# A change to a kernel

A Trainium2 kernel in raw Bass. Each change is traced through the code before it is run; then its result is given, and at the end why.

## The inputs

From the reference program:

~~~python
D_MODEL = 1024
BATCH = 1
SEQ = 1024
DEPTH = 1
CHUNK = 64
A_HEADS = 8
A_KV_HEADS = 2
A_HEAD_DIM = 64
A_GROUP = A_HEADS // A_KV_HEADS
A_WINDOW = 128
A_WIN_CHUNKS = A_WINDOW // CHUNK
A_KEYS = A_WIN_CHUNKS * CHUNK
B_HEADS = 4
B_HEAD_DIM = 128
CONV_WIDTH = 4
PEER_HEADS = 8
N_KEYS = 128
N_EXPERTS = N_KEYS * N_KEYS
PEER_QUERY_DIM = 256
PEER_TOPK = 16
PEER_TOKEN_BLOCK = 128
LN_EPS = 1e-5
NORM_EPS = 1e-6
DN_ALPHA = (2 * DEPTH) ** 0.25
DN_BETA = (8 * DEPTH) ** -0.25
A_Q_W = A_HEADS * A_HEAD_DIM
A_KV_W = A_KV_HEADS * A_HEAD_DIM
B_W = B_HEADS * B_HEAD_DIM
MIX_WIDTH = A_Q_W + B_W
IN_WIDTHS = (A_Q_W, A_KV_W, A_KV_W, 3 * B_W, B_W, B_HEADS, B_HEADS)
IN_PROJ_W = sum(IN_WIDTHS)
IN_SPLITS = tuple(int(s) for s in np.cumsum(IN_WIDTHS)[:-1])
kernel_name = 'hybrid_swa_gdn_peer_deepnorm'
_drawn_inputs = setup_inputs
def setup_inputs(seed: int = 0) -> dict:
    key = jax.random.key(seed)
    ks = jax.random.split(key, 20)
    f32 = jnp.float32
    L = DEPTH
    nrm = jax.random.normal
    x = nrm(ks[0], (BATCH, SEQ, D_MODEL), f32)
    ln_in_g = 1.0 + 0.02 * nrm(ks[1], (D_MODEL,), f32)
    ln_in_b = 0.02 * nrm(ks[2], (D_MODEL,), f32)
    col_scale = np.concatenate([np.ones(A_Q_W + A_KV_W), np.full(A_KV_W, DN_BETA),
                                np.ones(2 * B_W), np.full(B_W, DN_BETA),
                                np.ones(B_W + 2 * B_HEADS)]).astype(np.float32)
    w_in = nrm(ks[3], (L, D_MODEL, IN_PROJ_W), f32) * (D_MODEL ** -0.5) * jnp.asarray(col_scale)
    conv_w = nrm(ks[4], (L, CONV_WIDTH, 3 * B_W), f32) * (CONV_WIDTH ** -0.5)
    a_sinks = nrm(ks[5], (L, A_HEADS), f32)
    b_a_log = jnp.log(jax.random.uniform(ks[6], (L, B_HEADS), f32, minval=1.0, maxval=16.0))
    dt = jnp.exp(jax.random.uniform(ks[7], (L, B_HEADS), f32, minval=math.log(1e-3), maxval=math.log(1e-1)))
    b_dt_bias = dt + jnp.log(-jnp.expm1(-dt))
    b_norm_w = 1.0 + 0.02 * nrm(ks[8], (L, B_HEAD_DIM), f32)
    w_out = nrm(ks[9], (L, MIX_WIDTH, D_MODEL), f32) * (MIX_WIDTH ** -0.5) * DN_BETA
    ln1_g = 1.0 + 0.02 * nrm(ks[10], (L, D_MODEL), f32)
    ln1_b = 0.02 * nrm(ks[11], (L, D_MODEL), f32)
    w_query = nrm(ks[12], (L, D_MODEL, PEER_HEADS * PEER_QUERY_DIM), f32) * (D_MODEL ** -0.5)
    sub_keys = nrm(ks[13], (L, PEER_HEADS, 2, N_KEYS, PEER_QUERY_DIM // 2), f32) * ((PEER_QUERY_DIM // 2) ** -0.5)
    expert_u = nrm(ks[14], (L, N_EXPERTS, D_MODEL), f32) * (D_MODEL ** -0.5)
    expert_v = nrm(ks[15], (L, N_EXPERTS, D_MODEL), f32) * DN_BETA
    ln2_g = 1.0 + 0.02 * nrm(ks[16], (L, D_MODEL), f32)
    ln2_b = 0.02 * nrm(ks[17], (L, D_MODEL), f32)
    return {'x': x, 'ln_in_g': ln_in_g, 'ln_in_b': ln_in_b, 'w_in': w_in, 'conv_w': conv_w,
            'a_sinks': a_sinks, 'b_a_log': b_a_log, 'b_dt_bias': b_dt_bias, 'b_norm_w': b_norm_w,
            'w_out': w_out, 'ln1_g': ln1_g, 'ln1_b': ln1_b, 'w_query': w_query, 'sub_keys': sub_keys,
            'expert_u': expert_u, 'expert_v': expert_v, 'ln2_g': ln2_g, 'ln2_b': ln2_b}
def setup_inputs(seed=0):
    import zlib
    import numpy as np
    out = dict(_drawn_inputs(seed))
    spreads = {}
    factors = {'a_sinks': 4.608, 'b_norm_w': 3.216, 'ln2_g': 2.858, 'ln2_b': 2.874}
    for name, (base, spread) in spreads.items():
        noise = np.random.default_rng([zlib.crc32(name.encode()), seed]).standard_normal(out[name].shape)
        drawn = base * np.exp(spread * noise) if base else spread * noise
        out[name] = __import__('jax').numpy.asarray(drawn.astype(out[name].dtype))
    for name, factor in factors.items():
        out[name] = (out[name] * factor).astype(out[name].dtype)
    return out
~~~

## The kernel

This version passes the check below. Parts that the changes do not touch are left out, as marked.

~~~python
import concourse.bass as bass
from concourse import mybir
from collections import namedtuple
from contextlib import ExitStack
import numpy as np
P = 128
S = 1024
D = 1024
T = S // P
KD = D // P
CHUNK = 64
AH, AKV, AD = 8, 2, 64
BH, BD = 4, 128
TAPS = 4
PH, NK, TOPK = 8, 128, 16
SLOTS = PH * TOPK
NCQ = AH * AD // P
NCONV = 3 * BH
NZ = BH
IN_W = 2824
AV, CONV0, Z0 = NCQ, NCQ + 1, NCQ + 1 + NCONV
NPROJ = Z0 + NZ
PAIR_ROWS = [(0, 1, 16, 0), (1, 2, 8, 16), (2, 3, 5, 24), (3, 4, 4, 29), (4, 5, 3, 33), (5, 8, 2, 36), (8, 16, 1, 42)]
NCAND = 50
FIRST_ROWS = [(0, 1, 8, 0), (1, 2, 4, 8), (2, 4, 2, 12), (4, 8, 1, 16)]
NFIRST = 20
LEAST = -3.0e38
NU = 8
NV = 8
NSTEP = P // 4
HEADS_UP = 31
NPIECE = 50
USEG = 32
VSEG = 16
VECTOR_AT = [0, 2, 5, 8, 11, 14, 17, 19, 21, 23, 25, 27, 30, 31, 34, 36, 38, 40, 42, 43, 46, 48, 50] + [52] * 8 + [
    64, 65, 66, 67, 68, 69, 70, 72, 73, 74, 75, 76, 77, 78, 79, 80, 81, 82, 83]
TENSOR_AT = [0, 2, 5, 8, 11, 14, 17, 19, 21, 23, 25, 27, 30, 31, 33, 36, 39, 40, 42, 43, 46, 48, 50,
             51, 52, 53, 54, 55, 56, 57, 58] + VECTOR_AT[31:49] + [88]
SCALAR_AT = [1, 2, 6, 8, 11, 14, 17, 19, 21, 23, 25, 27, 30, 31, 34, 37, 38, 40, 42, 43, 46, 48, 50] + VECTOR_AT[23:]
TENSOR_AT[35], TENSOR_AT[48], TENSOR_AT[49], SCALAR_AT[39] = 70, 88, 89, 76
def phase(numbers, halves):
    return dict(zip(numbers, halves))
def tensor_phase(vector, **more):
    at = {n: half + half % 2 for n, half in vector.items() if n < 23}
    at.update({int(n[1:]): half for n, half in more.items()})
    return at
def route_phase(first, per_half):
    return {f"n{23 + i}": first + i // per_half for i in range(8)}
EARLY_MIX = phase(range(7), [69, 71, 76, 79, 79, 84, 85])
EARLY_MIX_PE = phase(range(7), [70, 70, 82, 84, 90, 92, 94])
EARLY_MIX_ACT = phase(range(7), [70, 72, 83, 84, 90, 92, 94])
LATE_MIX = phase(list(range(7, 23)) + list(range(31, 37)),
                 [1, 2, 4, 5, 7, 8, 10, 11, 12, 13, 15, 15, 16, 17, 18, 20, 25, 26, 27, 28, 29, 30])
LATE_MIX_PE = tensor_phase(LATE_MIX, **route_phase(21, 2), n35=31)
NEXT_MIX = phase(list(range(23)) + list(range(31, 37)),
                 [31, 33, 34, 35, 36, 37, 38, 39, 40, 41, 43, 44, 45, 46, 47, 48, 49, 51, 51, 53, 55, 56, 57,
                  61, 61, 63, 63, 63, 63])
NEXT_MIX_PE = tensor_phase(NEXT_MIX, **route_phase(59, 2))
FIRST_TAIL = phase(range(37, 50), [33, 34, 38, 40, 42, 44, 46, 48, 50, 52, 54, 60, 61])
FIRST_TAIL_PE = {48: 60, 49: 62}
MIX = phase(list(range(23)) + list(range(31, 37)),
            [7, 9, 11, 13, 15, 17, 19, 21, 23, 25, 27, 29, 31, 33, 35, 36, 37, 39, 39, 41, 43, 45, 47,
             53, 55, 57, 59, 61, 63])
MIX_PE = tensor_phase(MIX, **route_phase(49, 1))
TAIL = phase(range(37, 50), [1, 3, 10, 14, 18, 20, 22, 26, 28, 30, 32, 50, 52])
TAIL_PE = {48: 51, 49: 54}
FOLD_SLOT, FOLDS = 1, 2
SUM_AT, ROWS_AT = 4, 6
CONVS = range(6, 18)
NCHUNK = 22
PARTS = [(0, 256), (256, 384), (640, 384)]
LATER = list(CONVS) + [c for c in range(NCHUNK) if c not in CONVS]
LOADS = list(range(NCHUNK)) + LATER
UNITS = [(c, c, 0) for c in range(NCHUNK)] + [(NCHUNK + i, c, p) for i, c in enumerate(LATER) for p in (1, 2)]
AHEAD = 2
BESIDE = [1] * 23 + [0] * 8 + [1] * 11 + [0] * 8
for _n in (1, 2, 10, 13, 14, 15, 20, 21):
    BESIDE[_n] += 1
ARENA = 8192
LN_EPS = 1e-5
NORM_EPS = 1e-6
ALPHA = 2.0 ** 0.25
NEG = -1.0e30
FAR = 1.0e30
CONST_COLS = {}
_at = 0
for _name, _n in (("ident", P), ("upto", P), ("after", P), ("decay_mask", P), ("ones", 1), ("chunk_of", 2),
                  ("level", 6 * P), ("ident_a", P), ("dist", 192), ("iota50", 50), ("iota_first", NFIRST)):
# ... lines 89 to 130 left out
def build(nc, consts, x, ln_in_g, ln_in_b, w_in, conv_w, a_sinks, b_a_log, b_dt_bias, b_norm_w, w_out,
# ... lines 132 to 135 left out
    with ctx:
# ... lines 137 to 139 left out
        def sem(name):
            return scope[0].enter_context(nc.semaphore(name))
        s_dve = sem("s_dve")
        s_act = sem("s_act")
# ... lines 144 to 150 left out
        proj_dram = nc.dram_tensor("proj_dram", (P, NPROJ, S), fp32).ap()
        h_dram = nc.dram_tensor("h_dram", (T, P, D), fp32).ap()
        ak_dram = nc.dram_tensor("ak_dram", (P, CHUNK + S), fp32).ap()
        gates = sb("gates", [P, 2, T, BH])
# ... lines 155 to 187 left out
        nl = sb("nl", [P, T * BH], c=a)[:, :]
# ... lines 189 to 192 left out
        hb = sb("hb", [P, 2, BH], c=a)
        gt = sb("gt", [P, 6, T * BH], c=a)
# ... lines 195 to 225 left out
        def load_weights(act, load):
            for at, src in columns_of(load):
                act.dma_start(wbuf[:, load % 4, :, at:at + src.shape[2]], src).then_inc(p_w[load % 4], 16)
# ... lines 229 to 241 left out
        def act_store(act, v):
# ... lines 243 to 246 left out
            dst = ak_dram[:, CHUNK + lo:CHUNK + lo + n] if c == NCQ else proj_dram[:, c - (c > NCQ), lo:lo + n]
            act.dma_start(dst, obuf[:, v % 2, 0:n]).then_inc(p_stored[v % 2], 16)
        def act_first(act, v):
# ... lines 250 to 256 left out
            if c in CONVS:
                i = c - CONVS[0] + (TAPS - 1) * NCONV
                nc.scalar.activation(ybuf[:, u, 0:n], unit_ps[u][:, past:past + n], ACT.Copy,
                                     scale=cw[:, i:i + 1]).then_inc(p_tap0[u], 1)
# ... lines 261 to 265 left out
            else:
# ... lines 267 to 269 left out
                nc.scalar.activation(obuf[:, u, 0:n], ybuf[:, u, 0:n], ACT.Copy, scale=cw[:, NTAP:NTAP + 1]).then_inc(s_act, 1)
# ... lines 271 to 283 left out
        def dve_unit(dve, v):
# ... lines 285 to 291 left out
            for back in range(1, TAPS):
# ... lines 293 to 295 left out
                nc.vector.scalar_tensor_tensor(y, ps, cw[:, i:i + 1], y, ALU.mult, ALU.add).then_inc(s_dve, 1)
# ... lines 297 to 300 left out
        with nc.Block() as block:
# ... lines 302 to 343 left out
            def _(dve):
# ... lines 345 to 356 left out
                def tile_factor(u):
                    dve.wait_ge(s_root, 1)
                    dve.sem_inc(s_root, -1)
                    nc.vector.tensor_scalar(st[:, u, 15:16], st[:, u, 12:13], st[:, u, 14:15], -1.0,
                                            ALU.mult, ALU.mult).then_inc(s_stats[u], 1)
                def tile_affine(u):
                    dve.wait_ge(s_norm[u], 1)
                    dve.sem_inc(s_norm[u], -1)
                    nc.vector.tensor_tensor(xin[:, u, :], xin[:, u, :], bc[:, 0:D], ALU.mult).then_inc(s_dve, 1)
# ... lines 366 to 387 left out
                tok = banks[2][:, 0:8 * T].rearrange("p (t g h) -> p t g h", g=2, h=BH)
                g4 = lambda i: gt[:, i, :].rearrange("p (t h) -> p t h", h=BH)
                nc.vector.tensor_tensor(g4(0), tok[:, :, 0, :], hb[:, 0, :].unsqueeze(1).to_broadcast([P, T, BH]),
# ... lines 391 to 393 left out
                nc.vector.scalar_tensor_tensor(gt[:, 1, :], gt[:, 0, :], -1.0, gt[:, 0, :], ALU.mult, ALU.min).then_inc(s_dve, 1)
# ... lines 395 to 415 left out
                nc.vector.tensor_tensor(nl, nl, gt[:, 4, :], ALU.mult).then_inc(s_dve, 1)
                dve.wait_ge(s_dve, 1)
                dve.sem_inc(s_dve, -1)
                nc.vector.tensor_tensor(nl, nl, gt[:, 1, :], ALU.mult).then_inc(s_dve, 1)
# ... lines 420 to 424 left out
                nc.vector.tensor_scalar(hb[:, 1, :], hb[:, 1, :], -1.0, None, ALU.mult).then_inc(s_dve, 1)
                dve.wait_ge(s_dve, 1)
                dve.sem_inc(s_dve, -1)
                nc.vector.tensor_tensor(gates[:, 0, :, :], g4(0), hb[:, 1, :].unsqueeze(1).to_broadcast([P, T, BH]),
                                        ALU.mult).then_inc(s_dve, 1)
# ... lines 430 to 434 left out
                nc.vector.reciprocal(gates[:, 1, :, :].rearrange("p t h -> p (t h)"), gt[:, 2, :]).then_inc(s_dve, 1)
# ... lines 436 to 480 left out
            def _(act):
# ... lines 482 to 488 left out
                def normalize(u):
                    act.wait_ge(s_stats[u], 1)
                    act.sem_inc(s_stats[u], -1)
                    nc.scalar.activation(xin[:, u, :], xin[:, u, :], ACT.Identity, bias=st[:, u, 15:16],
                                         scale=st[:, u, 14:15]).then_inc(s_norm[u], 1)
# ... lines 494 to 521 left out
                nc.scalar.activation(gt[:, 2, :], gt[:, 2, :], ACT.Exp, scale=-1.0).then_inc(s_act, 1)
# ... lines 523 to 525 left out
                nc.scalar.activation(gt[:, 3, :], gt[:, 1, :], ACT.Copy, bias=1.0).then_inc(s_act, 1)
# ... lines 527 to 561 left out
        qk_tok = view(0, 12, P)
        ML = view(0, 2, BH, P)
        wo = [view(0, D), view(3584, D)]
        vnew = view(1024, BH, P)
        qk_ch = view(1536, 12, P)
        kdec, kbe, vb = view(3072, BH, P), view(3584, BH, P), view(4096, BH, P)
        sq = view(4608, 8, P)
        wk = view(4608, 2 * BH, P)
        gU, bI = view(5632, BH, P), view(6144, BH, P)
        yT = view(5632, KD, P)
        DT = view(6656, BH, P)
        on = view(6656, BH, P)
        MT, intraT = view(7168, BH, P), view(7680, BH, P)
# ... lines 575 to 598 left out
        St = sb("St", [P, BH, P], c=b)
        pre = sb("pre", [P, D], c=b)
        pr = pre[:, :].rearrange("p (h n) -> p h n", n=256)
        sc = pr[:, :, CHUNK:CHUNK + 192]
        prT = pre[:, :].rearrange("p (i n) -> p i n", n=P)
        h1n = sb("h1n", [P, D], c=b)
        h1c = sb("h1c", [P, D], c=b)
        sink = sb("sink", [P, 2, AH], c=b)
        lnr = sb("lnr", [4 * KD, P], c=b)
        stb = sb("stb", [P, 16], c=b)
        eidx_n = sb("eidx_n", [P, SLOTS], u32, c=b)
        eidxT_n = sb("eidxT_n", [P, P], u32, c=b)
        egate_n = sb("egate_n", [P, SLOTS], c=b)
        egate = sb("egate", [P, SLOTS], c=b)
        eidx = sb("eidx", [P, 2, SLOTS], u32, c=b)
        eidxT = sb("eidxT", [P, 2, P], u32, c=b)
        dots = sb("dots", [P, 2, SLOTS], c=b)
        actT = sb("actT", [P, P], c=b)
        gl = actT
        turned_query = V[:, 4, :].rearrange("p (b k n) -> p b k n", b=2, n=P)
        st2 = stb
        b0 = banks[0]
        g = [banks[1][:, 0:512], banks[1][:, 512:1024], banks[2][:, 0:512], banks[2][:, 512:1024]]
        acc_ps = banks[3]
        heads = lambda a: a.rearrange("p (h n) -> p h n", h=BH)
        flat = lambda a: a.rearrange("p a n -> p (a n)")
        SS, RS, EG = sml[:, 0:8], sml[:, 8:16], sml[:, 16:32]
        CO = sml[:, 32:52].rearrange("p (c h) -> p c h", h=BH)
        NG4, SO = sml[:, 52:56], sml[:, 56:60]
        e_gc, e_rest, e_last = EG[:, 0:4], EG[:, 4:8], EG[:, 8:16]
        MX, SE, DEN, RD = att[:, 0:8], att[:, 8:16], att[:, 16:24], att[:, 24:32]
        b_raw = sem("b_raw")
        b_raw_free = sem("b_raw_free")
        b_load = sem("b_load")
        b_h1n_free = sem("b_h1n_free")
        b_wo_last = sem("b_wo_last")
        b_wo0 = sem("b_wo0")
        b_wo1 = sem("b_wo1")
        b_wo_free0 = sem("b_wo_free0")
        b_wo_free1 = sem("b_wo_free1")
        b_pre_in = sem("b_pre_in")
        b_pr_free = sem("b_pr_free")
        b_pr_done = sem("b_pr_done")
        b_tok_raw = sem("b_tok_raw")
        b_squared = sem("b_squared")
        b_root_in = sem("b_root_in")
        b_root = sem("b_root")
# ... lines 646 to 651 stand in the diff
        b_gexp = sem("b_gexp")
        b_arg = sem("b_arg")
        b_decayed = sem("b_decayed")
        b_kk = sem("b_kk")
        b_lvM = sem("b_lvM")
        b_lvP0 = sem("b_lvP0")
        b_lvP = sem("b_lvP")
        b_lvPs = sem("b_lvPs")
        b_lvQ = sem("b_lvQ")
        b_lvX = sem("b_lvX")
        b_wk_ps = sem("b_wk_ps")
        b_wk_done = sem("b_wk_done")
        b_vps = sem("b_vps")
        b_vnew = sem("b_vnew")
        b_o_ds = sem("b_o_ds")
        b_o_done = sem("b_o_done")
        b_osq = sem("b_osq")
        b_state = sem("b_state")
        b_on_ready = sem("b_on_ready")
        b_onT_ps = sem("b_onT_ps")
        b_yT_b = sem("b_yT_b")
        b_osq_in = sem("b_osq_in")
        b_sc_ps = sem("b_sc_ps")
        b_sc_s = sem("b_sc_s")
        b_pexp = sem("b_pexp")
        b_exp_s = sem("b_exp_s")
        b_prT_ps = sem("b_prT_ps")
        b_prT_done = sem("b_prT_done")
        b_pv = sem("b_pv")
        b_pv_read = sem("b_pv_read")
        b_ya = sem("b_ya")
        b_yaT_ps = sem("b_yaT_ps")
        b_yT_a = sem("b_yT_a")
        b_mix_ps = sem("b_mix_ps")
        b_rows_ps = sem("b_rows_ps")
        b_lroot_in = sem("b_lroot_in")
        b_lroot = sem("b_lroot")
        b_norm_in = sem("b_norm_in")
        b_normed = sem("b_normed")
        b_h1 = sem("b_h1")
        b_h1T_ps = sem("b_h1T_ps")
        b_h1T = sem("b_h1T")
        b_scores = sem("b_scores")
        b_scores_read = sem("b_scores_read")
        b_soft = sem("b_soft")
        b_exped = sem("b_exped")
        b_fex = sem("b_fex")
# ... lines 699 to 740 left out
        def bc3(a, n=P):
            return a.unsqueeze(2).to_broadcast([a.shape[0], a.shape[1], n])
        def per_head(a):
            return a.unsqueeze(1).to_broadcast([P, BH, P])
# ... lines 745 to 757 left out
        with nc.Block() as block:
# ... lines 759 to 879 left out
            def _(pe):
                def level(l):
# ... lines 882 to 886 left out
                    for h in range(BH):
# ... lines 888 to 895 left out
                    for h in range(BH):
# ... lines 897 to 920 left out
                def chunk_values(c):
                    lo = 64 * c
                    for h in range(BH):
                        last = nc.tensor.matmul(g[2][lo:lo + 64, h * P:(h + 1) * P], wk[:, BH + h, lo:lo + 64], St[:, h, :],
                                                start=True, stop=True)
                    last.then_inc(b_vps, 1)
                def chunk_output(c):
# ... lines 928 to 930 left out
                    for h in range(BH):
# ... lines 932 to 935 left out
                    for h in range(BH):
                        last = nc.tensor.matmul(g[0][:, h * P:(h + 1) * P], kdec[lo:lo + 64, h, :], vnew[lo:lo + 64, h, :],
# ... lines 938 to 950 left out
                            last.then_inc((b_wo_free1 if k % 2 else b_wo_free0), 1)
                def norm_rows(r, s_ready):
                    for i in range(2):
                        for c in range(KD):
                            j = (r + i) * KD + c
                            last = nc.tensor.matmul(banks[1 + i][:, c * P:(c + 1) * P],
                                                    ident[0:4 * KD, j:j + 1].to_broadcast([4 * KD, P]),
                                                    lnr[:, :], start=True, stop=True)
                    last.then_inc(s_ready, 1)
                def queries(q):
                    for i in range(2 * q, 2 * q + 2):
                        o = banks[1 + i // 8][:, (i % 8) * P:(i % 8 + 1) * P]
                        for k in range(KD):
                            last = nc.tensor.matmul(o, wq[:, k, i * P:(i + 1) * P], h1T[:, k, :], start=k == 0, stop=k == KD - 1)
                    if q % 4 == 3:
                        last.then_inc(b_q_ps, 1)
                def sub_scores(half, s_ready):
                    for hp in range(8 * half, 8 * half + 8):
                        last = nc.tensor.matmul(banks[1 + half][:, (hp % 8) * P:(hp % 8 + 1) * P], qT[:, hp, :],
                                                turned_keys[:, hp, :], start=True, stop=True)
                    last.then_inc(s_ready, 1)
                def route(i, from_dram):
                    half, group = i % 2, i // 2
                    o = banks[1 + group // 2][:, 512 * (group % 2):512 * (group % 2) + 512]
                    if from_dram and i == 1:
                        pe.wait_ge(w_in, 16)
                        pe.sem_inc(w_in, -16)
                    for k in range(4 * half, 4 * half + 4):
                        w = w_part if from_dram and k == KD - 1 else wq[:, k, :]
                        last = nc.tensor.matmul(o, h1T[:, k, :], w[:, 512 * group:512 * group + 512], start=k == 0, stop=k == KD - 1)
                    if i in (3, 7):
                        last.then_inc(b_scores, 1)
                def piece(n, t, folded=True):
                    if n == 0:
                        pe.wait_ge(b_raw, 32)
                        pe.sem_inc(b_raw, -32)
                        for i in range(8):
                            nc.tensor.transpose(banks[1][:, i * P:(i + 1) * P], raw[:, CONV0 + i, :], ident)
                        for i in range(4):
                            last = nc.tensor.transpose(g[2][:, i * P:(i + 1) * P], raw[:, CONV0 + 8 + i, :], ident)
                        gate = gates[:, 0, t, :]
                        nc.tensor.matmul(g[3][:, 0:4], const("upto"), gate, start=True, stop=True)
                        nc.tensor.matmul(g[3][:, 4:8], const("after"), gate, start=True, stop=True)
                        for c in range(2):
                            nc.tensor.matmul(g[3][:, 8 + 4 * c:12 + 4 * c], const("chunk_of")[:, c:c + 1].to_broadcast([P, P]), gate,
                                             start=True, stop=True)
# ... lines 997 to 1004 stand in the diff
                            last = nc.tensor.transpose(g[2][:, i * P:(i + 1) * P], qk_tok[:, 8 + i, :], ident)
                        last.then_inc(b_tokT, 1)
                        pe.wait_ge(b_gu, 1)
                        pe.sem_inc(b_gu, -1)
                        nc.tensor.matmul(g[3], const("ones").to_broadcast([P, P]), gU, start=True, stop=False)
                        nc.tensor.matmul(g[3], const("upto"), bc3(NG4), start=False, stop=False)
                        nc.tensor.matmul(g[3], ident, per_head(const("decay_mask")), start=False, stop=True).then_inc(b_arg, 1)
                        turn_probs()
                    elif n == 3:
                        pe.wait_ge(b_qkch, 1)
                        pe.sem_inc(b_qkch, -1)
                        for h in range(BH):
                            nc.tensor.matmul(g[0][:, h * P:(h + 1) * P], qk_ch[:, 8 + h, :], qk_ch[:, 8 + h, :], start=True, stop=True)
                            nc.tensor.matmul(g[1][:, h * P:(h + 1) * P], qk_ch[:, 8 + h, :], qk_ch[:, h, :], start=True, stop=True)
                        nc.tensor.matmul(g[2], const("after"), bI, start=True, stop=True).then_inc(b_kk, 1)
                        values(0)
                    elif n == 4:
                        pe.wait_ge(b_pv_read, 1)
                        pe.sem_inc(b_pv_read, -1)
                        scores(1)
                        level(0)
                    elif n == 5:
                        level(1)
                    elif n == 6:
                        level(2)
                        turn_probs()
                    elif n == 7:
                        level(3)
                        values(1)
                    elif n == 8:
                        level(4)
                    elif n == 9:
                        level(5)
                    elif n == 10:
                        pe.wait_ge(b_lvX, 1)
                        pe.sem_inc(b_lvX, -1)
                        for h in range(BH):
                            nc.tensor.matmul(g[0][:, h * P:(h + 1) * P], XT[:, h, :], vb[:, h, :], start=True, stop=True)
                            last = nc.tensor.matmul(g[1][:, h * P:(h + 1) * P], kbe[:, h, :], XT[:, h, :], start=True, stop=True)
                        last.then_inc(b_wk_ps, 1)
                        pe.wait_ge(b_ya, 1)
                        pe.sem_inc(b_ya, -1)
                        for i in range(4):
                            last = nc.tensor.transpose(b0[:, 512 + i * P:512 + (i + 1) * P], ytok[:, i * P:(i + 1) * P], ident)
                        last.then_inc(b_yaT_ps, 1)
                        pe.wait_ge(b_wk_done, 1)
# ... lines 1051 to 1239 left out
                    segment(t + 2, 2)
                segment(T - 2, 1)
                segment(T - 1, 0)
                seed()
                norm_rows(2, t_ln)
                for i in range(NSTEP):
                    weighted(T - 1, i, True)
                boundary_rows()
                norm_rows(2, t_ln)
                boundary_rows()
            @block.scalar
            def _(act):
                def probs(hh):
                    act.wait_ge(b_sc_s, 1)
                    act.sem_inc(b_sc_s, -1)
                    for i in range(4):
                        h = 4 * hh + i
                        nc.scalar.activation(pr[:, i, CHUNK:CHUNK + 192], sc[:, i, :], ACT.Exp, bias=MX[:, h:h + 1],
                                             scale=float(AD) ** -0.5, accum_out=DEN[:, h:h + 1]).then_inc(s_act, 1)
                    act.wait_ge(s_act, 4)
                    act.sem_inc(s_act, -4)
                    act.sem_inc(b_pexp, 1)
                    nc.scalar.activation(SE[:, 4 * hh:4 * hh + 4], SE[:, 4 * hh:4 * hh + 4], ACT.Exp).then_inc(s_act, 1)
                    act.wait_ge(s_act, 1)
                    act.sem_inc(s_act, -1)
                    act.sem_inc(b_exp_s, 1)
                def turned():
                    act.wait_ge(b_prT_ps, 1)
                    act.sem_inc(b_prT_ps, -1)
                    nc.scalar.copy(flat(prT), b0[:, :]).then_inc(b_prT_done, 1)
                def level():
                    act.wait_ge(b_lvP, 1)
                    act.sem_inc(b_lvP, -1)
                    nc.scalar.copy(flat(Pm), g[0]).then_inc(b_lvPs, 1)
                def piece(n, t, folded=True):
                    if n == 0:
                        act.wait_ge(b_tok_raw, 1)
                        act.sem_inc(b_tok_raw, -1)
                        nc.scalar.activation(flat(sq), banks[1][:, :], ACT.Square).then_inc(b_squared, 1)
                        nc.scalar.activation(EG, g[3][:, 0:16], ACT.Exp).then_inc(s_act, 1)
                        nc.scalar.copy(vtok[:, 0, :], g[3][:, 128:256]).then_inc(s_act, 1)
                        act.wait_ge(s_act, 2)
                        act.sem_inc(s_act, -2)
                        act.sem_inc(b_gexp, 1)
                    elif n == 1:
                        act.wait_ge(b_root_in, 1)
                        act.sem_inc(b_root_in, -1)
# ... lines 1287 to 1292 stand in the diff
                        nc.scalar.copy(flat(qk_ch[:, 8:12, :]), g[2]).then_inc(s_act, 1)
                        act.wait_ge(s_act, 2)
                        act.sem_inc(s_act, -2)
                        act.sem_inc(b_qkch, 1)
                        act.wait_ge(b_arg, 1)
                        act.sem_inc(b_arg, -1)
                        nc.scalar.activation(flat(DT), g[3], ACT.Exp).then_inc(b_decayed, 1)
                        turned()
                    elif n == 5:
                        level()
                        probs(1)
                    elif n == 6:
                        level()
                        turned()
                    elif n in (7, 8, 9):
                        level()
                    elif n == 10:
                        act.wait_ge(b_wk_ps, 1)
                        act.sem_inc(b_wk_ps, -1)
                        act.sem_inc(b_wo_free0, 1)
                        act.sem_inc(b_wo_free1, 1)
                        nc.scalar.copy(flat(wk), banks[1][:, :]).then_inc(b_wk_done, 1)
                        act.wait_ge(b_yaT_ps, 1)
                        act.sem_inc(b_yaT_ps, -1)
                        nc.scalar.copy(flat(yT[:, 0:4, :]), b0[:, 512:1024]).then_inc(b_yT_a, 1)
                    elif n == 14:
                        act.wait_ge(b_osq_in, 1)
                        act.sem_inc(b_osq_in, -1)
                        nc.scalar.activation(flat(on), g[3], ACT.Square).then_inc(b_osq, 1)
                    elif n == 15:
                        act.wait_ge(b_oroot_in, 1)
                        act.sem_inc(b_oroot_in, -1)
                        nc.scalar.activation(SO, SO, ACT.Sqrt).then_inc(b_oroot, 1)
                    elif n == 20:
                        act.wait_ge(b_lroot_in, 1)
                        act.sem_inc(b_lroot_in, -1)
                        nc.scalar.activation(stb[:, 14:15], stb[:, 14:15], ACT.Sqrt).then_inc(b_lroot, 1)
                    elif n == 21:
                        act.wait_ge(b_norm_in, 1)
                        act.sem_inc(b_norm_in, -1)
                        nc.scalar.activation(pre[:, :], pre[:, :], ACT.Identity, bias=stb[:, 15:16], scale=stb[:, 14:15]).then_inc(b_normed, 1)
                    elif n == 22:
                        act.wait_ge(b_h1T_ps, 1)
                        act.sem_inc(b_h1T_ps, -1)
                        nc.scalar.copy(flat(h1T), b0[:, :]).then_inc(b_h1T, 1)
                    elif n == 26 and not folded:
# ... lines 1339 to 1397 left out
                def norm():
                    act.wait_ge(t_norm_in, 1)
                    act.sem_inc(t_norm_in, -1)
                    nc.scalar.activation(pre[:, :], pre[:, :], ACT.Identity, bias=st2[:, 15:16], scale=st2[:, 14:15]).then_inc(t_normed, 1)
# ... lines 1402 to 1436 left out
                for s in range(USEG):
                    at(SCALAR_AT, 2 * s, 1)
                    at(SCALAR_AT, 2 * s + 1, 1)
# ... lines 1440 to 1452 left out
                for s in range(VSEG):
                    if s in (4, 8, 12):
                        fill(1 + s // 4)
                    for half in (2 * (USEG + s), 2 * (USEG + s) + 1):
                        at(SCALAR_AT, half, 1)
# ... lines 1458 to 1486 left out
            def _(dve):
                def soften(hh, t):
                    dve.wait_ge(b_sc_ps, 1)
                    dve.sem_inc(b_sc_ps, -1)
                    for i in range(4):
                        nc.vector.scalar_tensor_tensor(sc[:, i, :], const("dist"), -float(AD) ** 0.5 * 2.0 ** -(4 * hh + i + 1),
                                                       b0[:, 256 * i:256 * i + 192], ALU.mult, ALU.add).then_inc(s_dve, 1)
# ... lines 1494 to 1506 left out
                    nc.vector.tensor_scalar(mx, mx, -float(AD) ** -0.5, None, ALU.mult).then_inc(s_dve, 1)
# ... lines 1508 to 1517 left out
                def divide(hh):
# ... lines 1519 to 1529 left out
                    nc.vector.tensor_tensor(ytok[:, 256 * hh:256 * hh + 256].rearrange("p (h d) -> p h d", d=AD),
                                            b0[:, 0:256].rearrange("p (h d) -> p h d", d=AD), bc3(r, AD), ALU.mult).then_inc(s_dve, 1)
                    dve.wait_ge(s_dve, 1)
                    dve.sem_inc(s_dve, -1)
                def mask(l):
                    nc.vector.tensor_tensor(ML[:, l % 2, :, :], MT, per_head(const("level")[:, l * P:(l + 1) * P]), ALU.mult).then_inc(s_dve, 1)
# ... lines 1536 to 1538 left out
                def grow(l):
                    if l == 0:
                        dve.wait_ge(b_lvP0, 1)
                        dve.sem_inc(b_lvP0, -1)
                        nc.vector.tensor_tensor(X, per_head(ident), heads(g[0]), ALU.subtract).then_inc(s_dve, 1)
# ... lines 1544 to 1546 left out
                    else:
                        dve.wait_ge(b_lvQ, 1)
                        dve.sem_inc(b_lvQ, -1)
                        nc.vector.tensor_tensor(XT, XT, heads(g[2]), ALU.subtract).then_inc(s_dve, 1)
                        if l < 5:
                            nc.vector.tensor_tensor(X, X, heads(g[1]), ALU.subtract).then_inc(s_dve, 1)
# ... lines 1553 to 1555 left out
                def new_values(c):
# ... lines 1557 to 1559 left out
                    nc.vector.tensor_tensor(vnew[lo:lo + 64, :, :], wk[lo:lo + 64, 0:BH, :], heads(g[2])[lo:lo + 64],
                                            ALU.subtract).then_inc(b_vnew, 1)
                def new_state(c):
                    nc.vector.tensor_tensor(St[:, :, :], St[:, :, :], bc3(e_last[:, 4 * c:4 * c + 4]), ALU.mult).then_inc(s_dve, 1)
                    dve.wait_ge(s_dve, 1)
                    dve.sem_inc(s_dve, -1)
                    nc.vector.tensor_tensor(St[:, :, :], St[:, :, :], heads(g[0]), ALU.add).then_inc(s_dve, 1)
# ... lines 1567 to 1580 left out
                def norm_factors(st, s_root, s_norm_in):
# ... lines 1582 to 1586 left out
                    nc.vector.tensor_scalar(st[:, 15:16], st[:, 12:13], st[:, 14:15], -1.0, ALU.mult, ALU.mult).then_inc(s_dve, 1)
# ... lines 1588 to 1593 left out
                    dve.wait_ge(s_dve, h1 - h0)
                    dve.sem_inc(s_dve, -(h1 - h0))
                    for h in range(h0, h1):
                        nc.vector.match_replace(values(h), order[:, h, 0:8], values(h), LEAST).then_inc(s_dve, 1)
                    dve.wait_ge(s_dve, h1 - h0)
                    dve.sem_inc(s_dve, -(h1 - h0))
                score = lambda hp: banks[1 + hp // 8][:, (hp % 8) * P:(hp % 8 + 1) * P]
                def piece(n, t):
                    beta = gates[:, 1, t, :]
                    top, itop, ftop, cand, cid, best, ibest, fbest, fex, den, eq, first, eq_first = lists_for(t)
                    if n == 0:
                        nc.vector.tensor_tensor(gU, per_head(const("upto")), bc3(gates[:, 0, t, :]), ALU.mult).then_inc(s_dve, 1)
                        nc.vector.tensor_tensor(bI, per_head(ident), bc3(beta), ALU.mult).then_inc(s_dve, 1)
                        nc.vector.tensor_scalar(NG4, gates[:, 0, t, :], -1.0, None, ALU.mult).then_inc(s_dve, 1)
                        dve.wait_ge(s_dve, 3)
                        dve.sem_inc(s_dve, -3)
                        dve.sem_inc(b_gu, 1)
                    elif n == 1:
                        dve.wait_ge(b_squared, 1)
                        dve.sem_inc(b_squared, -1)
                        nc.vector.reduce_sum(SS, sq, AX.X).then_inc(s_dve, 1)
                        dve.wait_ge(s_dve, 1)
                        dve.sem_inc(s_dve, -1)
                        nc.vector.tensor_scalar(SS, SS, NORM_EPS, None, ALU.add).then_inc(s_dve, 1)
                        dve.wait_ge(s_dve, 1)
                        dve.sem_inc(s_dve, -1)
                        dve.sem_inc(b_root_in, 1)
                        dve.wait_ge(b_pr_free, 1)
                        dve.sem_inc(b_pr_free, -1)
                        pad()
                        soften(0, t)
                    elif n == 2:
                        dve.wait_ge(b_root, 1)
                        dve.sem_inc(b_root, -1)
                        dve.wait_ge(b_gexp, 1)
                        dve.sem_inc(b_gexp, -1)
                        nc.vector.reciprocal(RS, RS).then_inc(s_dve, 1)
                        dve.wait_ge(s_dve, 1)
                        dve.sem_inc(s_dve, -1)
                        nc.vector.tensor_scalar(CO[:, 0, :], RS[:, 0:4], float(BD) ** -0.5, None, ALU.mult).then_inc(s_dve, 1)
                        nc.vector.tensor_copy(CO[:, 2, :], RS[:, 4:8]).then_inc(s_dve, 1)
                        nc.vector.tensor_tensor(CO[:, 3, :], RS[:, 4:8], e_rest, ALU.mult).then_inc(s_dve, 1)
                        nc.vector.tensor_tensor(CO[:, 4, :], RS[:, 4:8], e_gc, ALU.mult).then_inc(s_dve, 1)
                        dve.wait_ge(s_dve, 4)
                        dve.sem_inc(s_dve, -4)
                        nc.vector.tensor_tensor(CO[:, 1, :], CO[:, 0, :], e_gc, ALU.mult).then_inc(s_dve, 1)
# ... lines 1640 to 1651 stand in the diff
                        dve.sem_inc(b_pv_read, 1)
                        pad()
                        dve.wait_ge(b_decayed, 1)
                        dve.sem_inc(b_decayed, -1)
                        dve.wait_ge(b_kk, 1)
                        dve.sem_inc(b_kk, -1)
                        nc.vector.tensor_tensor(MT, DT, heads(g[2]), ALU.mult).then_inc(s_dve, 1)
                        dve.wait_ge(s_dve, 1)
                        dve.sem_inc(s_dve, -1)
                        nc.vector.tensor_tensor(MT, MT, heads(g[0]), ALU.mult).then_inc(s_dve, 1)
                        dve.wait_ge(s_dve, 1)
                        dve.sem_inc(s_dve, -1)
                        nc.vector.tensor_tensor(intraT, DT, heads(g[1]), ALU.mult).then_inc(s_dve, 1)
                        dve.wait_ge(s_dve, 1)
                        dve.sem_inc(s_dve, -1)
                        mask(0)
                        mask(1)
                    elif n == 5:
                        grow(0)
                        soften(1, t)
                    elif n in (6, 7, 8, 9):
                        grow(n - 5)
                        mask(n - 4)
                    elif n == 10:
                        grow(5)
                        divide(1)
                        dve.sem_inc(b_ya, 1)
                        dve.sem_inc(b_pr_done, 1)
                    elif n == 11:
                        new_values(0)
                    elif n == 12:
                        dve.wait_ge(b_o_ds, 1)
                        dve.sem_inc(b_o_ds, -1)
                        new_state(0)
                        dve.sem_inc(b_state, 1)
                    elif n == 13:
                        new_values(1)
                    elif n == 14:
                        dve.wait_ge(b_o_ds, 1)
                        dve.sem_inc(b_o_ds, -1)
                        dve.sem_inc(b_osq_in, 1)
                        if streamed(t):
                            dve.sem_inc(w_free, 1)
                        new_state(1)
                        nc.vector.tensor_copy(vtok[:, 1, :], vtok[:, 0, :]).then_inc(s_dve, 1)
                        dve.wait_ge(s_dve, 1)
                        dve.sem_inc(s_dve, -1)
                    elif n == 15:
# ... lines 1700 to 1704 left out
                        nc.vector.tensor_scalar(SO, SO, 1.0 / BD, NORM_EPS, ALU.mult, ALU.add).then_inc(s_dve, 1)
# ... lines 1706 to 1708 left out
                    elif n == 16:
# ... lines 1710 to 1714 left out
                        nc.vector.tensor_tensor(on, heads(g[3]), bc3(SO), ALU.mult).then_inc(b_on_ready, 1)
                    elif n == 17:
                        dve.wait_ge(b_onT_ps, 1)
                        dve.sem_inc(b_onT_ps, -1)
                        nc.vector.tensor_tensor(yT[:, 4:8, :], zt, heads(g[1]), ALU.mult).then_inc(s_dve, 1)
# ... lines 1720 to 1724 left out
                    elif n == 20:
# ... lines 1726 to 1729 left out
                        nc.vector.scalar_tensor_tensor(pre[:, :], pre[:, :], ALPHA, b0[:, :], ALU.mult, ALU.add).then_inc(s_dve, 1)
# ... lines 1731 to 1735 left out
                    elif n == 22:
# ... lines 1737 to 1740 left out
                        nc.vector.tensor_tensor(pre[:, :], pre[:, :], banks[1][:, :], ALU.mult).then_inc(s_dve, 1)
# ... lines 1742 to 1777 left out
                    elif n == 37:
# ... lines 1779 to 1781 left out
                        nc.vector.tensor_scalar(ftop[:, :, 0, :], ftop[:, :, 0, :], float(NK), None, ALU.mult).then_inc(s_dve, 1)
# ... lines 1783 to 1785 left out
                        for dst, src, table in ((cand, tv, PAIR_ROWS), (cid, ftop, PAIR_ROWS), (first, ftop, FIRST_ROWS)):
                            for i0, i1, w, at in table:
                                o = dst[:, :, at:at + (i1 - i0) * w].rearrange("p h (i j) -> p h i j", j=w)
                                nc.vector.tensor_tensor(o, src[:, :, 0, i0:i1].unsqueeze(3).to_broadcast([P, PH, i1 - i0, w]),
                                                        src[:, :, 1, 0:w].unsqueeze(2).to_broadcast([P, PH, i1 - i0, w]),
# ... lines 1791 to 1818 left out
                    elif 40 <= n <= 47:
# ... lines 1820 to 1827 left out
                        for rank, width, places, hits, ids in halves:
                            nc.vector.tensor_tensor(hits, hits, ids[:, h, :].unsqueeze(1).to_broadcast([P, 8, width]),
                                                    ALU.mult).then_inc(s_dve, 1)
# ... lines 1831 to 1838 left out
                    elif n == 48:
# ... lines 1840 to 1850 left out
                        nc.vector.tensor_tensor(egate_n[:, :].rearrange("p (h k) -> p h k", h=PH), best,
                                                den[:, 1, :].unsqueeze(2).to_broadcast([P, PH, TOPK]), ALU.mult).then_inc(s_dve, 1)
# ... lines 1853 to 1862 left out
                def dot(t, c, rows=h1c[:, :]):
                    dve.wait_ge(g_u[c % NU], u_arrived(t, c))
                    ins = nc.vector.tensor_tensor_reduce(out=U[:, c % NU, :], in0=U[:, c % NU, :], in1=rows, scale=1.0,
                                                         scalar=0.0, op0=ALU.mult, op1=ALU.add, accum_out=dots[:, 0, c:c + 1])
# ... lines 1867 to 1870 left out
                def dot_halves(t, c, rows):
                    dve.wait_ge(g_u[c % NU], u_arrived(t, c))
                    for half in range(2):
                        lo = D // 2 * half
                        ins = nc.vector.tensor_tensor_reduce(out=U[:, c % NU, lo:lo + D // 2], in0=U[:, c % NU, lo:lo + D // 2],
                                                             in1=rows[:, lo:lo + D // 2], scale=1.0, scalar=0.0, op0=ALU.mult,
# ... lines 1877 to 1888 left out
                def next_rows(src, s_free):
                    nc.vector.tensor_copy(h1c[:, :], src).then_inc(s_dve, 1)
# ... lines 1891 to 1897 left out
                def scale_gates():
                    dve.wait_ge(g_gelu, 1)
                    dve.sem_inc(g_gelu, -1)
                    nc.vector.tensor_tensor(gl[:, :], gl[:, :], egate[:, :], ALU.mult).then_inc(s_dve, 1)
# ... lines 1902 to 1907 left out
                def norm():
# ... lines 1909 to 1912 left out
                    nc.vector.tensor_tensor(pre[:, :], pre[:, :], banks[1][:, :], ALU.mult).then_inc(s_dve, 1)
# ... lines 1914 to 1952 left out
                nc.vector.tensor_scalar(sink[:, 1, :], sink[:, 0, :], float(AD) ** 0.5, None, ALU.mult).then_inc(s_dve, 1)
# ... lines 1954 to 1963 left out
                for s in range(USEG):
                    dot(0, 4 * s)
                    dot(0, 4 * s + 1)
                    at(VECTOR_AT, 2 * s, 1)
                    dot(0, 4 * s + 2)
                    dot(0, 4 * s + 3)
                    at(VECTOR_AT, 2 * s + 1, 1)
# ... lines 1971 to 1973 left out
                for half in range(2 * USEG, 2 * (USEG + VSEG)):
                    at(VECTOR_AT, half, 1)
# ... lines 1976 to 2012 left out
~~~

## The check

Each version is built for the chip and then run in the instruction-level simulator with its race detector on. The run must end, and the outputs must be finite and agree with the reference within bounds. A version can fail by a data race, a semaphore race, a deadlock, NaN or inf, wrong values, a read of memory that it has not written, or a refusal by the build. The simulator fills memory that was never written with NaN and refuses most reads of bytes that still belong to an earlier tile. The race detector takes semaphore waits and drains, with what follows from them, as order. Queue order serves between TensorE's matmuls and transposes, except in the row-tile case below; on another engine it does not order a compute instruction's write after an earlier compute instruction's read, whatever the distance. It also counts as data races, when nothing orders them, two engines on one PSUM bank and 32-partition quadrant, reads included; two matmuls from different row tiles of one tiling mode into one bank and quadrant; and two Pool instructions in which different Q7 cores both read or both write the same 16 partitions, the cores being counted from each operand's start partition. A wait on an engine's compute instruction covers its earlier compute instructions. Most reads of SBUF or PSUM bytes last written under another tensor's name are refused, padding included.

## Change 1, to the kernel above

~~~diff
--- before.py
+++ after.py
@@ -646,6 +646,7 @@
         b_oroot_in = sem("b_oroot_in")
         b_oroot = sem("b_oroot")
         b_tok_done = sem("b_tok_done")
+        b_factors = sem("b_factors")
         b_tokT = sem("b_tokT")
         b_qkch = sem("b_qkch")
         b_gu = sem("b_gu")
@@ -997,8 +998,8 @@
                         nc.tensor.transpose(g[3][:, 128:256], raw[:, AV, :], ident).then_inc(b_tok_raw, 1)
                         scores(0)
                     elif n == 2:
-                        pe.wait_ge(b_tok_done, 1)
-                        pe.sem_inc(b_tok_done, -1)
+                        pe.wait_ge(b_tok_done, 2)
+                        pe.sem_inc(b_tok_done, -2)
                         for i in range(8):
                             nc.tensor.transpose(banks[1][:, i * P:(i + 1) * P], qk_tok[:, i, :], ident)
                         for i in range(4):
@@ -1287,6 +1288,18 @@
                         nc.scalar.activation(RS, SS, ACT.Sqrt).then_inc(b_root, 1)
                         probs(0)
                     elif n == 2:
+                        act.wait_ge(b_factors, 1)
+                        act.sem_inc(b_factors, -1)
+                        for h in range(BH):
+                            nc.scalar.activation(vb[:, h, :], heads(g[2])[:, h, :], ACT.Copy, scale=gates[:, 1, t, h:h + 1]).then_inc(s_act, 1)
+                        act.wait_ge(b_factors, 1)
+                        act.sem_inc(b_factors, -1)
+                        for dst, i in ((kdec, 3), (kbe, 4)):
+                            for h in range(BH):
+                                nc.scalar.activation(dst[:, h, :], heads(g[1])[:, h, :], ACT.Copy, scale=CO[:, i, h:h + 1]).then_inc(s_act, 1)
+                        act.wait_ge(s_act, 3 * BH)
+                        act.sem_inc(s_act, -(3 * BH))
+                        act.sem_inc(b_tok_done, 1)
                         act.wait_ge(b_tokT, 1)
                         act.sem_inc(b_tokT, -1)
                         nc.scalar.copy(flat(qk_ch[:, 0:8, :]), banks[1][:, :]).then_inc(s_act, 1)
@@ -1640,12 +1653,12 @@
                         nc.vector.tensor_tensor(CO[:, 4, :], CO[:, 4, :], beta, ALU.mult).then_inc(s_dve, 1)
                         dve.wait_ge(s_dve, 2)
                         dve.sem_inc(s_dve, -2)
-                        for dst, src, i in ((qk_tok[:, 0:4, :], g[0], 0), (qk_tok[:, 4:8, :], g[0], 1), (qk_tok[:, 8:12, :], g[1], 2),
-                                            (kdec, g[1], 3), (kbe, g[1], 4)):
-                            nc.vector.tensor_tensor(dst, heads(src), bc3(CO[:, i, :]), ALU.mult).then_inc(s_dve, 1)
-                        nc.vector.tensor_tensor(vb, heads(g[2]), bc3(beta), ALU.mult).then_inc(s_dve, 1)
-                        dve.wait_ge(s_dve, 6)
-                        dve.sem_inc(s_dve, -6)
+                        dve.sem_inc(b_factors, 1)
+                        nc.vector.tensor_tensor(qk_tok[:, 8:12, :], heads(g[1]), bc3(CO[:, 2, :]), ALU.mult).then_inc(b_factors, 1)
+                        for i in range(2):
+                            nc.vector.tensor_tensor(qk_tok[:, 4 * i:4 * i + 4, :], heads(g[0]), bc3(CO[:, i, :]), ALU.mult).then_inc(s_dve, 1)
+                        dve.wait_ge(s_dve, 2)
+                        dve.sem_inc(s_dve, -2)
                         dve.sem_inc(b_tok_done, 1)
                     elif n == 4:
                         divide(0)
~~~

### Trace

1. The diff, in order:
 - A new semaphore `b_factors`.
 - PE piece 2: the wait and decrement on `b_tok_done` go from 1 to 2.
 - ACT piece 2: wait `b_factors` 1, minus 1, four Copy activations `g[2]` to `vb`; wait `b_factors` 1 again, minus 1, eight activations `g[1]` to `kdec` and `kbe`; wait `s_act` 12, then `b_tok_done` +1.
 - DVE piece 2: `sem_inc(b_factors, 1)`, one product from `g[1]` to `qk_tok[:, 8:12]` with `.then_inc(b_factors, 1)`, two products from `g[0]`, wait `s_dve` 2, then `b_tok_done` +1. Removed are the kdec, kbe and vb products and the wait on 6.

2. Coverage. The old loop had five products plus `vb`, six in all. Now DVE writes rows 8:12 with CO 2, rows 0:4 with CO 0 and rows 4:8 with CO 1. ACT writes kdec with CO 3, kbe with CO 4 and vb with beta. For h = 0, 1, 2 and 3, the scale `CO[:, i, h:h + 1]` is [128, 1], and `gates[:, 1, t, h:h + 1]` equals `beta[:, h]`. The values are the same as before.

3. Operand legality. The ACT inputs are fp32 PSUM slices of 128 columns, the outputs are SBUF and the scale is a [P, 1] pointer. The passing `act_first` uses the same form, `ACT.Copy` with `scale=cw[:, i:i + 1]`, and the Trainium skill's ScalarE page allows a per-partition scale and PSUM reads.

4. PSUM banks. `g[0]` and `g[1]` are the two halves of `banks[1]`, `g[2]` the first half of `banks[2]`; 512 fp32 is 2 KiB, one bank each. Can ACT and DVE meet in one bank? During vb, ACT reads `g[2]` and DVE reads `g[1]` or `g[0]`. ACT's reads of `g[1]` come after its second `b_factors` wait. Two increments have been consumed by then, the second of them made by the completed DVE read of `g[1]`; DVE then touches only `g[0]`. By total count the banks are apart.

5. Does PE overwrite a bank too early? PE writes `banks[1]` and `g[2]` after `b_tok_done` reaches 2. One increment follows DVE's wait on `s_dve` 2, the other ACT's wait on `s_act` 12. The `g[1]` product has no s_dve count of its own, but it is an earlier DVE instruction than the two waited for, and a wait covers earlier ones. Both increments are needed, so 2 has one meaning.

6. Arena writes by ACT. kdec is at 3072, kbe at 3584 and vb at 4096; `wo[1]` spans 3584 to 4608. Are earlier readers finished? The previous tile's kdec reads by PE lead to `b_o_ds`, which DVE waits for at piece 14. The mix matmuls that read `wo` precede the DVE piece 20 that adds `b0`; the exact wait there is left out. DVE's `b_factors` increment follows them, so ACT inherits whatever order the DVE writes of the same views had before. Inside the tile, wo loads are released by ACT at piece 10, after `b_wk_ps`, by which time PE has read kbe and vb. Nothing opens here.

7. CO and the fresh factors. DVE waits `s_dve` 2 after CO 1 and the multiplied CO 4, and waited on 4 for CO 0, 2, 3 and 4 before. Then `sem_inc(b_factors, 1)` follows. ACT reads finished factors. The next rewriting of CO is a tile later, after `b_tok_done` from ACT went through PE and back to DVE by `b_kk` in piece 4. This closes.

8. s_act counting. ACT's `probs(0)` ends at zero. Then 4 + 8 = 12 increments, wait 12, minus 12: zero. The two copies afterwards wait for 2 as before.

9. Deadlock? DVE piece 2 needs `b_root` and `b_gexp`, given in ACT pieces 1 and 0. ACT piece 2 needs only DVE piece 2 up to the `qk_tok[:, 8:12]` product. PE needs both. No cycle appears.

10. `b_factors` by hand, tile 0. Value 0. DVE's sequencer adds 1. Right behind it the product is issued, with nothing from ACT waited for, and adds 1 on completion. ACT: wait 1, minus 1, four activations issued, wait 1, minus 1.
 Schedule a: +1 gives 1, ACT passes, minus 1 gives 0, product +1 gives 1, ACT passes, 0.
 Schedule b: +1, product +1 gives 2, ACT's first wait passes at 2, minus 1 gives 1, second wait passes, 0.
 Both give right values and both reach 0, so a real chip would be served.

11. Is this ordered as the check demands? The second increment and the first wait stand on different engines. An order would need an edge from ACT's first wait or decrement to DVE's product, or from the product to ACT's first wait. DVE has no ACT wait between `dve.sem_inc(b_factors, 1)` and the product. ACT's first wait asks for 1, which the first increment alone gives. So the product's increment can land before, between or after ACT's first wait and its decrement. That is an increment not ordered with a wait on the same semaphore. The decrement too runs unordered against that increment.

12. Does the printed code elsewhere leave two increments of one semaphore open against a wait for 1? `b_o_ds` is raised again only after DVE's `b_state`; `b_prT_ps` and `b_lvP` are returned by `b_prT_done` and `b_lvPs`; `s_stats[u]`, `s_norm[u]` and `p_w[load % 4]` have one semaphore per slot; `b_raw` gets 32 and is waited for at 32. For `b_scores` and `b_q_ps`, raised twice by PE, the consumers are left out, so they settle nothing. The tile-to-tile reuse of `b_factors` is ordered through `b_tok_done`, but inside a tile nothing returns.

13. Weighing. Values, banks, arena reuse and counts close. What stays open is `b_factors`: two increments in flight against two successive waits for 1 with decrements between. It occurs in the first tile's piece 2 on any schedule, since the missing edge does not depend on timing. The doubt is whether same-queue increments, harmless in sum, are accepted by the detector. The forecast is a semaphore race on `b_factors`.

Verdict before the run: it fails with a semaphore race (chance of passing: 27 in 100).

### Result

The version deadlocked.

~~~text
DeadlockException: Deadlock detected!
simulate(): machine quiescent with 5 timeline(s) still parked — deadlock:
  Core 0: PE waits for ACT, ACT waits for PE.
  The program has branches, so an instruction said to be still to come may never run.
  Core 0: PE is stuck at I-6532 (EventSemaphore, just before kernel.py:1004): b_tok_done (Sem180) is 1 and must be >= 2. ACT I-10982 (EventSemaphore, just before kernel.py:1305) would add 1, but comes 19 instructions after I-10959, where ACT is stuck; 6 more instructions would add to it.
  Core 0: ACT is stuck at I-10959 (EventSemaphore, just before kernel.py:1367): w_x (Sem238) is 0 and must be >= 1. PE I-6565 (Matmult, kernel.py:1126) would add 1, but comes 30 instructions after I-6532, where PE is stuck; 28 more instructions would add to it.
  Core 0: SP is stuck at I-1394 (EventSemaphore, just before kernel.py:776): b_pr_done (Sem173) is 0 and must be >= 1. DVE I-13079 (EventSemaphore, just before kernel.py:1878) would add 1, but comes 141 instructions after I-12902, where DVE is stuck; 3 more instructions would add to it.
  Core 0: PL is stuck at I-1719 (EventSemaphore, just before kernel.py:819): g_ufree0 (Sem254) is 0 and must be >= 1. PE I-7258 (Matmult, kernel.py:1162) would add 1, but comes 615 instructions after I-6532, where PE is stuck; 88 more instructions would add to it.
  Core 0: DVE is stuck at I-12902 (EventSemaphore, just before kernel.py:1543): b_pv (Sem213) is 0 and must be >= 1. PE I-6628 (Matmult, kernel.py:920) would add 1, but comes 84 instructions after I-6532, where PE is stuck; 7 more instructions would add to it.
~~~

## Trying a fix

PE stands in piece 2 at `b_tok_done` 1 of 2. The missing increment is ACT's, from its piece 2. ACT stands before that piece, at `w_x` 0, which PE I-6565 would raise 30 instructions after I-6532, so past its own piece 2. The waits of DVE, SP and PL follow from these. The tables fit tile 1: `TENSOR_AT[2]` is 5, `SCALAR_AT[2]` 6. The wait for `w_x` likely ends ACT's step of halves 4 and 5, before half 6. Previously ACT's piece 2 only consumed what PE's piece 2 made, so a later half was right; `pe.wait_ge(b_tok_done, 2)` made it a producer too, which step 9 missed by leaving out the schedule. ACT's piece must come no later than PE's. Moving it to half 5 leaves PE and DVE alone. `EARLY_MIX_ACT[2]` 83 against `EARLY_MIX_PE[2]` 82 is the same slip.

~~~diff
--- before.py
+++ after.py
@@ -37,5 +37,5 @@
 TENSOR_AT = [0, 2, 5, 8, 11, 14, 17, 19, 21, 23, 25, 27, 30, 31, 33, 36, 39, 40, 42, 43, 46, 48, 50,
              51, 52, 53, 54, 55, 56, 57, 58] + VECTOR_AT[31:49] + [88]
-SCALAR_AT = [1, 2, 6, 8, 11, 14, 17, 19, 21, 23, 25, 27, 30, 31, 34, 37, 38, 40, 42, 43, 46, 48, 50] + VECTOR_AT[23:]
+SCALAR_AT = [1, 2, 5, 8, 11, 14, 17, 19, 21, 23, 25, 27, 30, 31, 34, 37, 38, 40, 42, 43, 46, 48, 50] + VECTOR_AT[23:]
 TENSOR_AT[35], TENSOR_AT[48], TENSOR_AT[49], SCALAR_AT[39] = 70, 88, 89, 76
 def phase(numbers, halves):
@@ -49,5 +49,5 @@
 EARLY_MIX = phase(range(7), [69, 71, 76, 79, 79, 84, 85])
 EARLY_MIX_PE = phase(range(7), [70, 70, 82, 84, 90, 92, 94])
-EARLY_MIX_ACT = phase(range(7), [70, 72, 83, 84, 90, 92, 94])
+EARLY_MIX_ACT = phase(range(7), [70, 72, 82, 84, 90, 92, 94])
 LATE_MIX = phase(list(range(7, 23)) + list(range(31, 37)),
                  [1, 2, 4, 5, 7, 8, 10, 11, 12, 13, 15, 15, 16, 17, 18, 20, 25, 26, 27, 28, 29, 30])
~~~

At half 5 ACT supplies its `b_tok_done` before it waits for `w_x`; its factors need only DVE's piece 2, and PE then returns `b_tokT`. Counts and space stay. The product's increment of `b_factors` is ordered after the increment that the first wait counts, so no race is expected there. The main risk is the later tables: `NEXT_MIX` and `NEXT_MIX_PE` both put piece 2 at half 34, and the order inside that half is left out. Chance of passing: 66 in 100.

The patched version passed the check.

The run confirms that the deadlock is gone and that `b_factors` raises no race; the patched version was not run on a chip. The half-5 move cures the fault and gives up only ACT's later slot. The `w_x` placement guesses at left-out lines. "must come no later" is too strong: a later half is safe where no ACT wait on later PE work intervenes. So "the same slip" at 83 is unproven.

## Why change 1 failed

Each engine waits in program order, so a new wait of PE on ACT may not cross a wait of ACT on later PE work. The rule comes from the message and from queue order in the code. Before the change DVE alone fed `b_tok_done`, and ACT's piece 2 could stand a half later without holding PE's piece 2. A chip would hang too, since these are real semaphore waits in each engine's own stream.

The trace in hindsight. Step 9 went wrong. It said "ACT piece 2 needs only DVE piece 2" and "No cycle appears", treating the pieces as if nothing stood between them. The printed tables and the loops `at(SCALAR_AT, 2 * s, 1)` put the new producer one half behind its consumer. The work between is in lines left out, yet the mismatch was a visible reason to doubt. Step 5 should also have asked whether ACT can reach its increment.

Steps 11 and 13 named a semaphore race on `b_factors`. The patched version keeps both increments and both waits, and passes. DVE issues `dve.sem_inc(b_factors, 1)` before the product, so the product's increment is ordered after the one that ACT's first wait counts. An increment that a wait did not count is safe when ordered after those it counted. Step 11 looked only for an edge between ACT's first wait and the product. Step 10's count was right.

To carry over. When a change adds an engine as a producer in a hand-scheduled pipeline, compare the slot at which the tables place its increment with the slot of the consumer's wait, and look for any wait that the producer meets before its increment and that needs work the consumer does only after its own wait, directly or through another engine.
